# A change to a kernel

A Trainium2 kernel in raw Bass. Each change is traced through the code before it is run; then its result is given, and at the end why.

## The inputs

From the reference program:

~~~python
D_MODEL = 2048
BATCH = 1
SEQ = 256
DEPTH = 1
N_Q_HEADS = 16
N_KV_HEADS = 4
Q_GROUP = N_Q_HEADS // N_KV_HEADS
HEAD_DIM = 128
WINDOW = 128
BLOCK = 128
ATTN_WIDTH = N_Q_HEADS * HEAD_DIM
KV_WIDTH = N_KV_HEADS * HEAD_DIM
SSM_WIDTH = D_MODEL // 2
SSM_GROUP = 16
SSM_GROUPS = SSM_WIDTH // SSM_GROUP
SSM_STATE = 64
DT_MIN = 1e-3
DT_MAX = 1e-1
PEER_HEADS = 8
N_KEYS = 128
N_EXPERTS = N_KEYS * N_KEYS
PEER_QDIM = 256
PEER_HALF = PEER_QDIM // 2
PEER_TOPK = 16
PEER_TOKEN_BLOCK = 128
RMS_EPS = 1e-6
IN_WIDTH = ATTN_WIDTH + 2 * KV_WIDTH + SSM_WIDTH + 2 * D_MODEL
IN_SPLITS = (ATTN_WIDTH, ATTN_WIDTH + KV_WIDTH, ATTN_WIDTH + 2 * KV_WIDTH,
             ATTN_WIDTH + 2 * KV_WIDTH + SSM_WIDTH,
             ATTN_WIDTH + 2 * KV_WIDTH + SSM_WIDTH + D_MODEL)
MIX_WIDTH = D_MODEL
ATTN_WIDTH_2 = MIX_WIDTH // 2
REC_WIDTH = MIX_WIDTH - ATTN_WIDTH_2
N_ATTN_HEADS = 8
V_HEAD_DIM = ATTN_WIDTH_2 // N_ATTN_HEADS
QK_NOPE_DIM = 128
QK_ROPE_DIM = 64
Q_BLOCK = 128
def setup_inputs(seed=0):
    out = dict(first_inputs(seed))
    for name, value in second_inputs(seed + 1).items():
        if name != "x":
            out[name + "_2"] = value
    return out
def setup_inputs(seed=0):
    import zlib
    import numpy as np
    out = dict(_drawn_inputs(seed))
    spreads = {}
    factors = {'mix_norm_g': 3.569,
     'q_norm_g': 6.414,
     'k_norm_g': 6.442,
     'attn_sink': 3.943,
     'ssm_a_re': 64.0,
     'q_norm_g_2': 2.703,
     'k_head_norm_g_2': 2.68,
     'b_rgate_2': 6.192,
     'b_igate_2': 2.901,
     'ffn_norm_g_2': 7.547,
     'ssm_b_re': 2.902,
     'ssm_b_im': 2.893,
     'ssm_c_re': 2.805,
     'ssm_c_im': 2.923,
     'ffn_norm_g': 4.398,
     'conv_b_2': 3.257,
     'attn_out_norm_g_2': 2.903,
     'rec_out_norm_g_2': 2.909}
    for name, (base, spread) in spreads.items():
        noise = np.random.default_rng([zlib.crc32(name.encode()), seed]).standard_normal(out[name].shape)
        drawn = base * np.exp(spread * noise) if base else spread * noise
        out[name] = __import__('jax').numpy.asarray(drawn.astype(out[name].dtype))
    for name, factor in factors.items():
        out[name] = (out[name] * factor).astype(out[name].dtype)
    return out
~~~

## The kernel

This version passes the check below. Parts that the changes do not touch are left out, as marked.

~~~python
from contextlib import ExitStack
import numpy as np
import concourse.bass as bass
from concourse import mybir
F32 = mybir.dt.float32
I32 = mybir.dt.int32
U32 = mybir.dt.uint32
ALU = mybir.AluOpType
ACT = mybir.ActivationFunctionType
AX = mybir.AxisListType.X
ds = bass.ds
P = 128
T = 256
NT = T // P
D = 2048
KD = D // P
SLOTS = 8
SLOT = 2048
KS = 4
EPS = 1e-6
ROUND = 12582912.0
TWO_PI_BELOW = float(np.nextafter(np.float32(2 * np.pi), np.float32(0)))
HUGE = 1e30
NQ, NKV, HD, WINDOW = 16, 4, 128, 128
GQ = NQ // NKV
SSM_W = 1024
SSM_K = SSM_W // P
PAIRS = 4
NKEY, TOPK, PH = 128, 16, 8
UNITS = NT * PH
TOK_G = P // TOPK
GRP = P // TOK_G
RING = 8
GATHERS = 2 * UNITS * TOPK
DENSE = 32
SKIP = 32768
Q_LORA, KV_LORA, ROPE, NH2 = 512, 256, 64, 8
NOPE = 128
QKD = NOPE + ROPE
W_C = Q_LORA + KV_LORA + ROPE
REC = 1024
CONV = 4
LRU_C = 8.0
ROPE_THETA = 10000.0
PI_A, PI_B = 6.28125, 0.0019340515136718750
PI_C = float(2 * np.pi - PI_A - PI_B)
R_U, R_QKV, R_GATE, R_GLU, R_AO, R_WO, R_PQ = 0, 1, 4, 8, 10, 12, 14
R_IN2, R_MID, R_WO2, R_PQ2 = 16, 19, 20, 22
B_U, B_QKV, B_GLU, B_AO, B_WO, B_PQ = 0, 1, 8, 12, 14, 16
# ... lines 50 to 62 stand in the diff
    def add(self, ins):
        ins.then_inc(self.sem, 1)
        self.n += 1
        return self.n
    def wait(self, upto=None):
        upto = self.n if upto is None else upto
        if upto:
            self.eng.wait_ge(self.sem, upto)
    def link(self, ins):
        self.add(ins)
        self.wait()
    def clear(self):
        self.wait()
        self.eng.sem_clear(self.sem)
        self.n = 0
def down_place(u, k):
    return TOPK + (u - 1) * 2 * TOPK + 2 * k + 1 if u else k
def up_place(u, g):
    return TOPK + u * 2 * TOPK + 2 * g if u < UNITS - 1 else GATHERS - TOPK + g
def quarter_at(n):
    return min(4 + max(n - TOPK, 0) * 3 // 2, 4 * DENSE)
def turned_at(n):
    u, g = divmod(n, GRP)
    return 2 * u + g // 8 if u and g % 8 == 7 and 2 * u + g // 8 < UNITS else None
GATE_T = 8
GATE_N = P // GATE_T
GATE_AT = {101 + 2 * i: i for i in range(GATE_N)} | {136 + 2 * i: GATE_N + i for i in range(GATE_N)}
FIRST_UP = 169
# ... lines 91 to 97 stand in the diff
        def sb(name, cols, dt=F32):
            return ctx.enter_context(nc.sbuf_tensor(name, [P, cols], dt))
        def sem(name):
            return ctx.enter_context(nc.semaphore(name))
        wring = sb("wring", SLOTS * SLOT)
        big = sb("big", SLOTS * SLOT)
        xs = sb("xs", NT * D)
        hs = sb("hs", NT * D)
        ht = sb("ht", KD * T)
        sc = sb("sc", 7168)
        cn = sb("cn", 912)
        wslot = wring[:, :].rearrange("p (s c) -> p s c", s=SLOTS)
        gslot = big[:, :].rearrange("p (s c) -> p s c", s=SLOTS)
        x = xs[:, :].rearrange("p (t c) -> p t c", t=NT)
        h = hs[:, :].rearrange("p (t c) -> p t c", t=NT)
        hT = ht[:, :].rearrange("p (k n) -> p k n", k=KD)
        uT = hs[:, 0:2048].rearrange("p (k n) -> p k n", k=SSM_K)
        yT = hs[:, 2048:4096].rearrange("p (k n) -> p k n", k=SSM_K)
        proj = big[:, 0:14336].rearrange("p (t c) -> p t c", t=NT)
        C_K, C_V, C_GA, C_GB = 2048, 2560, 3072, 5120
        ident = cn[:, 0:128]
        iota_t = cn[:, 128:384]
        mask_b = cn[:, 384:386]
        mask_c = cn[:, 416:544]
        quarter = cn[:, 544:546]
        nslope = cn[:, 546:562]
        sink = cn[:, 562:578]
        nsink = cn[:, 578:594]
        ssm_d = cn[:, 594:602]
        stat = cn[:, 602:634]
        iota16 = cn[:, 128:144]
        ones_c = cn[:, 636:637]
        par = cn[:, 640:752]
        tok_mod = cn[:, 752:760]
        tok_div = cn[:, 760:776]
        col_mask = cn[:, 776:904].rearrange("p (r c) -> p r c", r=4)
        row_a = cn[:, 904:912]
        psum = [ctx.enter_context(nc.psum_tensor(f"bank{i}", [P, 512], F32)) for i in range(8)]
        dense_bank = psum[0:4]
        tb = psum[4:6]
        mb = psum[6:8]
        x_loaded = sem("x_loaded")
        small_loaded = sem("small_loaded")
        wfull = [sem(f"wfull{b}") for b in range(SLOTS)]
        wused = [sem(f"wused{b}") for b in range(SLOTS)]
# ... lines 143 to 268 left out
        gain = sc[:, 0:D]
# ... lines 270 to 277 left out
        two = lambda r: sc[:, r[0]:r[1]].rearrange("p (c n) -> p c n", c=2)
        bre_e, bim_e, z_in, z_out, zi_e, phase, whole = map(two, (rA, rB, rZI, rZ, rE, rF, rR))
        states = (two(rD), two(rD2))
        b_pad = sc[:, rBP[0]:rBP[1]].rearrange("p (d a q f c) -> p d a q f c", d=2, a=2, q=PAIRS, f=2)
        b_t = sc[:, rBT[0]:rBT[1]].rearrange("p (d a n) -> p d a n", d=2, a=2)
        q_and_d = lambda s: (s // 4 * 2 + s % 2, s // 2 % 2)
        c_t = sc[:, rCT[0]:rCT[1]].rearrange("p (d a n) -> p d a n", d=2, a=2)
        c_p = sc[:, rCP[0]:rCP[1]].rearrange("p (j d q c) -> p j d q c", j=2, d=2, q=PAIRS)
        prm = sc[:, rPR[0]:rPR[1]].rearrange("p (j n) -> p j n", j=4)
# ... lines 287 to 289 left out
        pw = [sc[0:64, i * 128:(i + 1) * 128] for i in range(14)]
        step2 = sc[0:64, 1800:1802]
        (rQK, rSQ, rGQ, rQT, rVN, rDI, rS, rPT, rSM) = cut(0, [1280, 1280, 640, 1280, 256, 512, 768, 512, 64])
        qk = sc[:, rQK[0]:rQK[1]].rearrange("p (t j c) -> p t j c", t=NT, j=GQ + 1)
        qk_sq = sc[:, rSQ[0]:rSQ[1]]
        g_qk = sc[:, rGQ[0]:rGQ[1]].rearrange("p (j c) -> p j c", j=GQ + 1)
        qkT = sc[:, rQT[0]:rQT[1]].rearrange("p (j n) -> p j n", j=GQ + 1)
        v_sb = sc[:, rVN[0]:rVN[1]].rearrange("p (t c) -> p t c", t=NT)
        dist = sc[:, rDI[0]:rDI[1]].rearrange("p (t n) -> p t n", t=NT)
        NB = 3
        prob = sc[:, rS[0]:rS[1]].rearrange("p (i n) -> p i n", i=NB)
        probT = sc[:, rPT[0]:rPT[1]].rearrange("p (i k n) -> p i k n", i=2, k=NT)
        sm = sc[:, rSM[0]:rSM[1]]
# ... lines 303 to 308 left out
        dense_w = wring[:, 0:DENSE * T].rearrange("p (r n) -> p r n", r=DENSE)
# ... lines 310 to 313 left out
        hot_a = wring[:, 9216:9216 + GATE_T * DENSE].rearrange("p (n c) -> p n c", n=GATE_T)
        (rW2, rCA, rCB, rV, rIF, rTP, rPF, rIU, rPU, rP2, rIX, rIM, rGT, rSS, rAC, rGE, rWT, rWR, rDI2, rUI, rGM, rTM,
         rSL, rBL, rDO, rON, rTR, rCH, rRW, rRC, rHT, rKF, rKU, rFL) = cut(0, [256, 256, 256, 32, 32, 32, 32, 32, 16, 32, 16, 16, 32, 8, 32, 32, 16, 128, 256, 256,
                                  256, 768, 768, 1024, 2048, 128, 128, 1, 128, 4, DENSE, DENSE, DENSE, 16])
        assert rFL[1] <= 7168
        sub = lambda r: sc[:, r[0]:r[1]]
        usub = lambda r: sc[:, r[0]:r[1]].bitcast(U32)
        d_idx, u_idx, gate_m = usub(rDI2), usub(rUI), sub(rGM)
        tok_sel = sub(rTM).rearrange("p (t a n) -> p t a n", t=NT, a=3)
# ... lines 323 to 350 left out
        th_g, rr_g, ii_g = (sc[:, 2048 * i:2048 * (i + 1)] for i in range(3))
        k3 = lambda t: t.rearrange("p (k n) -> p k n", k=8)
        sq_g = big[:, 8832:10880]
        par_rows = sc[0:80, 6144:6272]
# ... lines 355 to 357 left out
        kn2 = sc[:, 0:2048].rearrange("p (t h c) -> p t h c", t=NT, h=NH2)
        krh = sc[:, 2048:3072].rearrange("p (t h c) -> p t h c", t=NT, h=NH2)
        qr2 = sc[:, 3072:4096].rearrange("p (t h c) -> p t h c", t=NT, h=NH2)
        qk2_sq = big[:, 1664:1664 + 3072]
        rope_t = big[:, 1664:1664 + 1024].rearrange("p (i t h c) -> p i t h c", i=2, t=NT, h=NH2)
        heads = (sc[:, 4096:6144], big[:, 1664:3712])
# ... lines 364 to 370 left out
        prob2 = (sc[:, 6144:6144 + W_S], sc[:, 6656:6656 + W_S])
# ... lines 372 to 380 left out
        w_ukv = a["w_ukv_2"][0].rearrange("(k p) n -> p k n", p=P)
        w_out2 = a["w_out_2"][0].rearrange("(k p) n -> p k n", p=P)
        w_in = a["w_in"][0].rearrange("(k p) n -> p k n", p=P)
        w_ao = a["w_attn_o"][0].rearrange("(k p) n -> p k n", p=P)
        w_ga = a["glu_w_a"][0].rearrange("(k p) n -> p k n", p=P)
        w_gb = a["glu_w_b"][0].rearrange("(k p) n -> p k n", p=P)
        w_out = a["w_out"][0].rearrange("(k p) n -> p k n", p=P)
        block = ctx.enter_context(nc.Block())
        @block.sync
        def _(sp):
            def fill(b, src, r):
                if not (isinstance(r, int) and r == 0):
                    sp.wait_ge(wused[b], uses(b, r))
                n = src.shape[1] * src.shape[2]
                dst = wslot[:, b, 0:n].rearrange("p (k n) -> p k n", k=src.shape[1])
                sp.dma_start(dst, src).then_inc(wfull[b], 16)
            def fill_round(w, r, col):
                for b in range(SLOTS):
                    k = (b % 4) * KS
                    fill(b, w[:, k:k + KS, ds(col + (b // 4) * 512, 512)], r)
            for t in range(NT):
                sp.dma_start(x[:, t, :], a["x"][0, t * P:(t + 1) * P, :]).then_inc(x_loaded, 16)
            fill_round(w_in, R_U, 3072)
            with sp.Fori(0, 3) as i:
                fill_round(w_in, i + R_QKV, i * 1024)
            with sp.Fori(0, 4) as i:
                fill_round(w_in, i + R_GATE, i * 1024 + 4096)
            with sp.Fori(0, 2) as i:
                for b in range(SLOTS):
                    w = w_ga if b % 4 < 2 else w_gb
                    k = (b % 2) * KS
                    fill(b, w[:, k:k + KS, ds(i * 1024 + (b // 4) * 512, 512)], i + R_GLU)
            with sp.Fori(0, 2) as i:
                fill_round(w_ao, i + R_AO, i * 1024)
            with sp.Fori(0, 2) as i:
                fill_round(w_out, i + R_WO, i * 1024)
            def query_weights(r_pq, w):
                for i in range(CHUNKS):
                    b, r = query_slot(i, r_pq)
                    sp.wait_ge(wused[b], r)
                    sp.dma_start(wslot[:, b, :], w[i]).then_inc(wfull[b], 16)
            query_weights(R_PQ, a["peer_w_query"])
            def dense_experts(layer, r_pq, down_t, up_t):
                sp.wait_ge(pop_dve, 5 * layer + 5)
                for r in range(DENSE):
# ... lines 426 to 432 stand in the diff
                for m in range(DENSE):
                    b, n = m % 2, layer * DENSE + m
                    if m < 2:
                        sp.wait_ge(sdn_used, (layer + 1) * DENSE)
                    else:
                        sp.wait_ge(sup_used, n - 1)
                    for j in range(4):
                        c, r = divmod(4 * m + j, DENSE)
                        key = sp.value_load(dense_u[0:1, r:r + 1], min_val=0, max_val=NKEY - 1)
                        sp.dma_start(sup[:, b, j, :], up_t[c][ds(key, 1)].rearrange("r p c -> (r p) c")).then_inc(
                            sup_full[b], 16)
                sp.wait_ge(sup_used, DENSE * (layer + 1))
            dense_experts(0, R_PQ, a["dense_down"], a["dense_up"])
            for r in range(3):
                for b in range(SLOTS):
                    k, g = (b % 4) * KS, b // 4
                    lo, hi = ((0, 512), (512, W_C))[g] if r == 0 else (W_C + (2 * r - 2 + g) * 512,
                                                                     W_C + (2 * r - 1 + g) * 512)
                    fill(b, w_in2[:, k:k + KS, lo:hi], R_IN2 + r)
            for b in range(3):
                fill(b, w_uq[:, :, b * 512:(b + 1) * 512], R_MID)
            for b in range(4):
                fill(3 + b, w_ukv[:, :, b * 512:(b + 1) * 512], R_MID)
            sp.wait_ge(wused[7], R_MID)
            sp.sem_inc(wfull[7], 16)
            for r, k0 in ((0, 8), (1, 0)):
                for b in range(SLOTS):
                    k = k0 + (b % 2) * KS
                    fill(b, w_out2[:, k:k + KS, (b // 2) * 512:(b // 2 + 1) * 512], R_WO2 + r)
            query_weights(R_PQ2, a["peer_w_q_2"])
            dense_experts(1, R_PQ2, a["dense_down_2"], a["dense_up_2"])
            sp.wait_ge(x_dense, 16)
            sp.wait_ge(x_rows, 48)
            sp.dma_start(out[0, 0:P, :], x[:, 0, :]).then_inc(out_done, 16)
            for j in range(4):
                sp.wait_ge(x_rows, 48 + 4 * (j + 1))
                sp.dma_start(out[0, P + 32 * j:P + 32 * j + 32, :],
                             x[32 * j:32 * j + 32, 1, :]).then_inc(out_done, 16)
            sp.wait_ge(out_done, 16 * 5)
        @block.gpsimd
        def _(pool):
            st = Steps(pool, pls)
            st.add(pool.memset(ident, 0.0))
            st.add(pool.memset(cn[:, 384:546], 0.0))
            st.add(pool.memset(big[:, 16128:16384], 0.0))
            st.add(pool.memset(ones_c, 1.0))
            st.wait()
            st.add(pool.affine_select(out=ident, in_=ident, compare_op=ALU.not_equal, fill=1.0, base=0,
                                      pattern=[[-1, P]], channel_multiplier=1))
            st.link(pool.iota(iota_t, pattern=[[1, T]], base=0, channel_multiplier=0,
                             allow_small_or_imprecise_dtypes=True))
            for half in range(2):
                rows = slice(64 * half, 64 * half + 64)
                st.link(pool.memset(mask_b[rows, half:half + 1], 1.0))
                of_half = mask_c[rows, :].rearrange("p (q f c) -> p q f c", q=PAIRS, f=2)[:, :, half, :]
                st.link(pool.memset(of_half, 1.0))
            st.add(pool.memset(quarter[:, 1:2], 0.25))
            for i in range(NQ):
                st.add(pool.memset(nslope[:, i:i + 1], -float(2.0 ** (-8.0 * (i + 1) / NQ))))
            st.wait()
            pool.sem_inc(consts_ready, 1)
            with pool.Fori(0, SSM_K) as k:
                pool.wait_ge(bc_loaded, k * BC + BC)
                pool.wait_ge(bt_done, k + 1)
                for d in range(2):
                    for part in range(2):
                        pool.tensor_tensor(
                            b_pad[:, d, part], b_st[:, part, d].unsqueeze(2).broadcast_to([P, PAIRS, 2, 16]),
                            mask_b.unsqueeze(1).unsqueeze(3).broadcast_to([P, PAIRS, 2, 16]),
                            ALU.mult).then_inc(bpad_ready, 1)
            pool.wait_ge(y_evac, SSM_K + 1)
            st.link(pool.iota(dist, pattern=[[P, NT], [-1, T]], base=0, channel_multiplier=1,
# ... lines 505 to 511 left out
            def slot_free(layer, m):
# ... lines 513 to 519 left out
                if m < TOPK:
                    pool.wait_ge(dots_done, layer * UNITS * TOPK + m + 1)
                elif m >= GATHERS - TOPK:
                    pool.wait_ge(up_used, layer * UNITS * GRP + m - (GATHERS - TOPK) + (UNITS - 1) * GRP + 1)
                elif (m - TOPK) % 2 == 0:
                    pool.wait_ge(up_used, layer * UNITS * GRP + (m - TOPK) // 2 + 1)
                else:
                    pool.wait_ge(dots_done, layer * UNITS * TOPK + TOPK + (m - TOPK) // 2 + 1)
# ... lines 528 to 542 left out
            def gathers(layer, down, up):
                base = layer * UNITS
                for u in range(UNITS + 1):
                    for k in range(TOPK):
# ... lines 547 to 551 left out
                        if u < UNITS:
                            if k == 0:
                                pool.wait_ge(stage_ready, base + u + 1)
                            i = u * TOPK + k
# ... lines 556 to 573 left out
        def _(pe):
            def dense_slot(b, r, lhs, used, kt=KD, w_cols=512):
# ... lines 576 to 579 left out
                pe.wait_ge(wfull[b], uses(b, r) * 16 + 16)
# ... lines 581 to 586 left out
                mm.then_inc(wused[b], 1)
            def dense_slot_T(b, r, rhs, used):
# ... lines 589 to 591 left out
                pe.wait_ge(wfull[b], uses(b, r) * 16 + 16)
# ... lines 593 to 598 left out
                mm.then_inc(wused[b], 1)
# ... lines 600 to 681 left out
            def glu_part(b, r, used, kk):
# ... lines 683 to 691 left out
                if kk == KS - 1:
                    mm.then_inc(wused[b], 1)
# ... lines 694 to 774 left out
            def list_product(layer):
                pe.wait_ge(pop_dve, 5 * layer + 4)
                pe.matmul(tb[1][:, P:P + DENSE], ones_m, sub(rHT), start=True, stop=True).then_inc(pop_pe, 1)
            def turn_early(n):
                pe.wait_ge(spread_ready, n + 1)
                pe.matmul(tb[0][:, 256:256 + GRP], sub(rCA)[:, 0:P], tok_div, start=True, stop=True).then_inc(turned, 1)
            def query_chunk(layer, r_pq, b_pq, i):
                b, r = query_slot(i, r_pq)
                pe.wait_ge(pair_evac[i % 4 // 2], 2 * b_pq + (2 * (i // 4) + i % 2 - 1 if i >= 4 else 0))
                pe.wait_ge(wfull[b], 16 * r + 16)
                for part in range(4):
# ... lines 786 to 788 left out
                    if part == 3:
                        mm.then_inc(wused[b], 1)
# ... lines 791 to 808 left out
            def peer_scores(layer, r_pq, b_pq):
                transpose_tiles(h, h_ready, 2 + 4 * layer)
                pe.wait_ge(tb_evac, batches[0])
                for i in range(CHUNKS):
                    query_chunk(layer, r_pq, b_pq, i)
                key_scores(layer, b_pq, CHUNKS - 1)
                pe.wait_ge(sk_evac, CHUNKS * (layer + 1))
            def down_quarter(layer, i):
                r, part = divmod(i, 4)
                bank = dense_out[r // 2 % 2]
                if part == 0:
                    pe.wait_ge(sdn_full[r % 2], 16 * (layer * (DENSE // 2) + r // 2 + 1))
                    if r % 2 == 0 and r >= 4:
                        pe.wait_ge(dd_evac, layer * (DENSE // 2) + r // 2 - 1)
# ... lines 823 to 827 left out
            def up_part(layer, i):
                c, r = divmod(i, DENSE)
                m = i // 4
                if i == 0:
                    pe.wait_ge(dd_evac, (layer + 1) * (DENSE // 2))
# ... lines 833 to 835 left out
                if r % 4 == 0:
                    pe.wait_ge(sup_full[m % 2], 64 * (layer * (DENSE // 2) + m // 2 + 1))
                for t in range(NT):
                    mm = pe.matmul(dense_out[t][:, :], dense_w[:, r, t * P:(t + 1) * P], sup[:, m % 2, r % 4, :],
                                   start=(r == 0), stop=(r == DENSE - 1))
                if r % 4 == 3:
                    mm.then_inc(sup_used, 1)
            def turn_indices(n):
                pe.wait_ge(spread_ready, n + 1)
                pe.matmul(turn_bank[:, 0:GRP], sub(rCA)[:, 0:P], tok_div, start=True, stop=True).then_inc(turned, 1)
# ... lines 846 to 848 left out
            def turn_selections(layer, t):
# ... lines 850 to 852 left out
                for j in range(3):
                    tr = pe.transpose(gate_bank[:, j * P:(j + 1) * P], tok_sel[:, t, j, :], ident)
                tr.then_inc(sel_done, 1)
            def dense_gates(layer, hb):
                n, bank = layer * NT * GATE_N + hb, dense_out[hb // 2 % 2]
                pe.wait_ge(hot_ready, 2 * n + 2)
                if hb == 0:
                    pe.wait_ge(dd_evac, (layer + 1) * (DENSE // 2))
# ... lines 861 to 929 left out
            for b in range(SLOTS):
                dense_slot(b, R_IN2, hT, 2 * B_IN2, w_cols=512 if b < 4 else W_C - 512)
            for b in range(SLOTS):
                dense_slot_T(b, R_IN2 + 1, hT, 2 * (B_IN2 + 1))
            for b in range(SLOTS):
                if b == 4:
                    lru_gates()
                dense_slot_T(b, R_IN2 + 2, hT, 2 * (B_IN2 + 2))
# ... lines 938 to 948 left out
            for b in range(7):
                pair = b % 2
                pe.wait_ge(pair_evac[pair], 2 * (B_UQ + b // 2))
                pe.wait_ge(wfull[b], 16 * (uses(b, R_MID) + 1))
# ... lines 953 to 957 left out
                mm.then_inc(wused[b], 1)
            pe.sem_inc(wused[7], 1)
# ... lines 960 to 1016 left out
        def _(act):
# ... lines 1018 to 1063 left out
            for g in range(2):
                act.wait_ge(wused[4 * g + 3], R_U + 1)
# ... lines 1066 to 1069 left out
            def dense_evac(r, g, dest, col, n=512):
                act.wait_ge(wused[4 * g + 3], uses(4 * g + 3, r) + 1)
# ... lines 1072 to 1114 left out
            def attention_head(j, g, r, used):
# ... lines 1116 to 1143 left out
                act.wait_ge(wused[4 * g + 3], r + 1)
# ... lines 1145 to 1152 left out
            def peer_soft(u, b):
                act.wait_ge(topk_v, u + 1)
                act.activation(sub(rGT)[:, b * TOPK:(b + 1) * TOPK], sub(rTP)[:, b * TOPK:(b + 1) * TOPK], ACT.Exp,
                               bias=sub(rSS)[:, b:b + 1], accum_out=sub(rSS)[:, 2 + b:3 + b]).then_inc(topk_e, 1)
            def peer_head(layer, g, keys, r_pq, gain_after):
# ... lines 1158 to 1167 left out
                for i in range(CHUNKS):
                    b, r = query_slot(i, r_pq)
                    act.wait_ge(wused[b], r + 1)
# ... lines 1171 to 1179 left out
            def dense_gelu(layer, p):
                act.wait_ge(sdn_used, layer * DENSE + 2 * p + 2)
                act.activation(dense_w[:, 2 * p:2 * p + 2, :].rearrange("p r n -> p (r n)"), dense_out[p % 2][:, :],
                               ACT.Gelu).then_inc(dd_evac, 1)
            def second_one_hots(layer, hb):
# ... lines 1185 to 1190 left out
                i2, gate, minus = ([row[:, c + i:c + i + 1] for i in range(GATE_T)]
                                   for row in (selT[:, t, 1], selT[:, t, 2], tok_sel[:, t, 0]))
# ... lines 1193 to 1204 left out
            def row_gelu(n, b):
                act.wait_ge(dots_done, (n + 1) * TOPK)
                act.activation(sub(rGE)[:, b * TOPK:(b + 1) * TOPK], sub(rAC)[:, b * TOPK:(b + 1) * TOPK],
                               ACT.Gelu).then_inc(gelu_ready, 1)
            def peer_units(layer):
                base = layer * UNITS
                for u in range(UNITS):
                    for k in range(TOPK):
                        n, ahead = u * TOPK + k, 2 * u + k // 8
# ... lines 1214 to 1249 left out
            for g in range(2):
                n = 512 if g == 0 else W_C - 512
                dense_evac(R_IN2, g, c2, g * 512, n)
            act.wait_ge(c_msq, 1)
            act.activation(stat[:, 20:24], stat[:, 16:20], ACT.Sqrt).then_inc(c_rms, 1)
            def evac_T(r, g, dst):
                act.wait_ge(wused[4 * g + 3], uses(4 * g + 3, r) + 1)
# ... lines 1257 to 1260 left out
            evac_T(R_IN2 + 1, 0, xrT)
            evac_T(R_IN2 + 1, 1, xrT)
            evac_T(R_IN2 + 2, 0, ygT)
# ... lines 1264 to 1277 left out
            evac_T(R_IN2 + 2, 1, ygT)
# ... lines 1279 to 1292 left out
            def up_evac(b):
                act.wait_ge(wused[b], uses(b, R_MID) + 1)
# ... lines 1295 to 1344 left out
        def _(v):
# ... lines 1346 to 1367 left out
            bcast = lambda i: step2.unsqueeze(2).broadcast_to([64, 2, 64])
# ... lines 1369 to 1409 left out
            def ssm_tile(k):
# ... lines 1411 to 1413 left out
                v.tensor_tensor(c_t.rearrange("p d a n -> p (d a) n"),
                                mb[0][:, :].rearrange("p (j n) -> p j n", j=4),
                                mask_c.unsqueeze(1).broadcast_to([P, 4, P]), ALU.mult).then_inc(ct_evac, 1)
                v.wait_ge(ct_evac, k + 1)
                f = [prm[:, 2 + j, :].rearrange("p (d n) -> p d n", d=2)[:, :, ds(k * 4, 4)]
                     .unsqueeze(3).broadcast_to([P, 2, PAIRS, 32]) for j in range(2)]
                c = [c_t[:, :, j, :].rearrange("p d (q c) -> p d q c", q=PAIRS) for j in range(2)]
                t4 = [sc[:, r[0] + 256 * j:r[0] + 256 * (j + 1)] for r in (rA, rB) for j in range(2)]
# ... lines 1422 to 1431 left out
                for s in range(8):
                    q, d = q_and_d(s)
                    zr_e = states[s % 2]
                    both = lambda t: t.unsqueeze(1).broadcast_to([P, 2, T])
                    e = direction(rot[:, s % 2], d)
                    radius = prm[:, 0, ds(k * 4 + (d * 32 + q), 1)].broadcast_to([P, T])
# ... lines 1438 to 1471 left out
            st.add(v.tensor_reduce(tok_mod, ident.rearrange("p (g i) -> p i g", i=TOK_G), AX, ALU.add))
            st.add(v.tensor_reduce(tok_div, ident.rearrange("p (g i) -> p g i", i=TOK_G), AX, ALU.add))
            st.add(v.tensor_reduce(row_a, ident.rearrange("p (i k) -> p i k", k=TOPK), AX, ALU.add))
# ... lines 1475 to 1491 left out
            def attention_head(j, g, r, used):
# ... lines 1493 to 1497 left out
                st.link(v.tensor_reduce(sm[:, 0:10], qk_sq.rearrange("p (r c) -> p r c", c=HD), AX, ALU.add))
# ... lines 1499 to 1501 left out
                st.link(v.tensor_tensor(rows, rows, sm[:, 30:40].unsqueeze(2).broadcast_to([P, 10, HD]), ALU.mult))
                v.tensor_tensor(qk, qk, g_qk.unsqueeze(1).broadcast_to([P, NT, GQ + 1, HD]),
                                ALU.mult).then_inc(qk_ready, 1)
                def logits(u):
# ... lines 1506 to 1511 left out
                    st.link(v.tensor_reduce(sm[:, 40:41], prob[:, u % NB, :], AX, ALU.max, negate=True))
# ... lines 1513 to 1521 left out
                for u in range(UA):
                    if u >= 2:
                        take_o(u - 2)
                    if u == 4:
                        v.wait_ge(wused[4 * g + 1], r + 1)
# ... lines 1527 to 1547 left out
            with v.Fori(0, 2) as i:
                for g in range(2):
                    v.wait_ge(wused[4 * g + 3], i + R_AO + 1)
# ... lines 1551 to 1562 left out
            def add_to_x(r):
                with v.Fori(0, 2) as i:
                    for g in range(2):
                        v.wait_ge(wused[4 * g + 3], i + r + 1)
# ... lines 1567 to 1573 left out
            def choose_keys(layer, u, s):
                val, iu = sub(rV), usub(rIU)
                src, alt = kscore[:, u * 256 + s * P:u * 256 + (s + 1) * P], sub(rW2)[:, s * P:(s + 1) * P]
# ... lines 1577 to 1584 left out
            def square_scores(layer, part):
                some = slice(4 * part, 4 * part + 4)
                v.wait_ge(sk_evac, CHUNKS * layer + 4 * part + 4)
                for t in range(NT):
                    ins = v.scalar_tensor_tensor(squares[:, t, some], first_scores[:, t, some], 0.0,
                                                 first_scores[:, t, some], ALU.max, ALU.mult)
                ins.then_inc(pop_dve, 1)
            def rank_keys(layer):
                rank, col = sub(rRC)[:, 0:1], sub(rRC)[:, 1:2]
                more, tied = sub(rCA)[:, 0:P], sub(rCA)[:, P:2 * P]
                v.wait_ge(pop_pe, 3 * layer + 1)
                v.tensor_copy(pop, tb[0][:, 0:P]).then_inc(pop_dve, 1)
                v.wait_ge(pop_pe, 3 * layer + 2)
                st.link(v.tensor_copy(col, tb[1][:, 0:1]))
                st.add(v.tensor_scalar(more, pop, col, None, ALU.is_gt))
                st.link(v.scalar_tensor_tensor(tied, pop, col, below, ALU.is_equal, ALU.mult))
                st.link(v.tensor_tensor(more, more, tied, ALU.add))
                st.link(v.tensor_reduce(rank, more, AX, ALU.add))
                v.tensor_scalar(sub(rHT), iota_t[:, 0:DENSE], rank, chan, ALU.is_equal, ALU.mult).then_inc(pop_dve, 1)
            def list_keys(layer):
                v.wait_ge(pop_pe, 3 * layer + 3)
                st.add(v.tensor_copy(dense_keys, tb[1][:, P:P + DENSE]))
                st.link(v.tensor_copy(dense_u, tb[1][:, P:P + DENSE]))
                v.sem_inc(pop_dve, 1)
            def choose_pairs(u):
                val, cand = sub(rV), sub(rCA)
                b = u % 2
                c3 = cand.rearrange("p (a b) -> p a b", a=TOPK)
                st.link(v.tensor_tensor(c3, val[:, 0:16].unsqueeze(2).broadcast_to([P, 16, 16]),
                                        val[:, 16:32].unsqueeze(1).broadcast_to([P, 16, 16]), ALU.add))
                top = sub(rTP)[:, b * TOPK:(b + 1) * TOPK]
                pos = usub(rPU)
                st.link(v.max(top[:, 0:8], cand))
                st.add(v.max_index(pos[:, 0:8], top[:, 0:8], cand))
                st.link(v.match_replace(sub(rCB), top[:, 0:8], cand, -HUGE))
                st.link(v.max(top[:, 8:16], sub(rCB)))
                v.tensor_scalar(sub(rSS)[:, b:b + 1], top[:, 0:1], -1.0, None, ALU.mult).then_inc(topk_v, 1)
                st.link(v.max_index(pos[:, 8:16], top[:, 8:16], sub(rCB)))
            def decode(unit, u):
                b, t, hd = u % 2, u // PH, u % PH
                iu, p2, pos = usub(rIU), usub(rP2), usub(rPU)
                cols = slice(hd * TOPK, (hd + 1) * TOPK)
                mine = slice(u * TOPK, (u + 1) * TOPK)
                st.add(v.tensor_scalar(p2[:, 0:16], pos, 4, None, ALU.logical_shift_right))
# ... lines 1629 to 1642 stand in the diff
                st.link(v.tensor_tensor(match, tok_sel[:, t, 0, cols].unsqueeze(2).broadcast_to([P, TOPK, DENSE]),
                                        dense_keys.unsqueeze(1).broadcast_to([P, TOPK, DENSE]), ALU.is_equal))
                st.link(v.tensor_reduce(sub(rFL), match, AX, ALU.max))
                st.link(v.scalar_tensor_tensor(sub(rIM), sub(rFL), float(SKIP), sub(rIX), ALU.mult, ALU.add))
                v.tensor_copy(d_idx[:, mine], sub(rIM)).then_inc(stage_ready, 1)
                v.tensor_tensor(sub(rCA)[:, 0:P].rearrange("p (i k) -> p i k", i=TOK_G),
                                sub(rIM).unsqueeze(1).broadcast_to([P, TOK_G, TOPK]),
                                tok_mod.unsqueeze(2).broadcast_to([P, TOK_G, TOPK]),
                                ALU.mult).then_inc(spread_ready, 1)
                v.wait_ge(topk_e, unit + 1)
                st.link(v.reciprocal(sub(rSS)[:, 4 + b:5 + b], sub(rSS)[:, 2 + b:3 + b]))
                gate = tok_sel[:, t, 2, cols]
                st.link(v.tensor_scalar(gate, sub(rGT)[:, b * TOPK:(b + 1) * TOPK], sub(rSS)[:, 4 + b:5 + b], None,
                                        ALU.mult))
                st.link(v.tensor_scalar(sub(rFL), sub(rFL), -1.0, 1.0, ALU.mult, ALU.add))
                st.link(v.tensor_tensor(gate_m[:, mine], sub(rFL), gate, ALU.mult))
            def collect(unit, u):
                v.wait_ge(turned, unit + 1)
                rows = tb[0][:, 256:256 + GRP] if u < 2 else turn_bank[:, 0:GRP]
                v.tensor_copy(u_idx[:, u * GRP:(u + 1) * GRP], rows).then_inc(stage_t_ready, 1)
            def row_dot(layer, u, k):
                m, n = down_place(u, k), (layer * UNITS + u) * TOPK + k
                if n:
                    v.wait_ge(dots_done, n)
                v.wait_ge(row_full[m % RING], 16 * (layer * (GATHERS // RING) + m // RING + 1))
                i = u % 2 * TOPK + k
                v.tensor_tensor_reduce(dot_out, gslot[:, m % RING, :], h[:, u // PH, :], 1.0, 0.0, ALU.mult, ALU.add,
                                       sub(rAC)[:, i:i + 1]).then_inc(dots_done, 1)
            def spread_weights(n, u):
                b = u % 2
                v.wait_ge(gelu_ready, n + 1)
                st.link(v.tensor_tensor(sub(rWT), gate_m[:, u * TOPK:(u + 1) * TOPK],
                                        sub(rGE)[:, b * TOPK:(b + 1) * TOPK], ALU.mult))
                v.tensor_tensor(sub(rWR).rearrange("p (i k) -> p i k", i=TOK_G),
                                sub(rWT).unsqueeze(1).broadcast_to([P, TOK_G, TOPK]),
                                tok_mod.unsqueeze(2).broadcast_to([P, TOK_G, TOPK]),
                                ALU.mult).then_inc(wrep_ready, 1)
            def weight_blocks(n, u):
                if n >= 2:
                    v.wait_ge(up_used, (n - 1) * GRP)
                v.wait_ge(v_done, n + 1)
                v.tensor_tensor(
                    w_blocks[:, u % 2].rearrange("p (q r) c -> p q r c", q=4),
                    turn_bank[:, GRP:2 * GRP].rearrange("p (q r) -> p q r", q=4).unsqueeze(3)
                    .broadcast_to([P, 4, 4, 32]),
                    col_mask.unsqueeze(1).broadcast_to([P, 4, 4, 32]), ALU.mult).then_inc(stat_ready, 1)
# ... lines 1689 to 1696 left out
            def add_dense(layer, c):
                v.wait_ge(sup_used, layer * DENSE + (c + 1) * (DENSE // 4))
# ... lines 1699 to 1703 left out
            def take_selections(layer, t):
                v.wait_ge(sel_done, layer * NT + t + 1)
                v.tensor_scalar(tok_sel[:, t, 0, :], gate_bank[:, 2 * P:3 * P], -1.0, None, ALU.mult).then_inc(sel_ready, 1)
                v.tensor_copy(selT[:, t].rearrange("p a n -> p (a n)"), gate_bank[:, 0:3 * P]).then_inc(sel_ready, 1)
            def first_one_hots(layer, hb):
# ... lines 1709 to 1714 left out
                v.tensor_tensor(hot_a, selT[:, t, 0, c:c + GATE_T].unsqueeze(2).broadcast_to([P, GATE_T, DENSE]),
                                dense_keys.unsqueeze(1).broadcast_to([P, GATE_T, DENSE]),
                                ALU.is_equal).then_inc(hot_ready, 1)
            def take_gates(layer, b):
                v.wait_ge(gate_done, layer * GRP + b + 1)
                if b == 0:
                    v.wait_ge(dd_evac, (layer + 1) * (DENSE // 2))
                w = dense_w[:, :, b * 16:(b + 1) * 16]
                v.tensor_tensor(w, gate_bank[:, 0:16 * DENSE].rearrange("p (n r) -> p r n", r=DENSE), w,
                                ALU.mult).then_inc(gate_evac, 1)
            def peer_units(layer):
# ... lines 1726 to 1740 left out
                for u in range(UNITS + 1):
                    for k in range(TOPK):
                        n = u * TOPK + k
# ... lines 1744 to 1770 left out
                        for c in range(4):
                            if up_part_at(n - 1) < DENSE * (c + 1) <= up_part_at(n):
# ... lines 1773 to 1814 left out
            for g in range(2):
                v.wait_ge(pair_evac[g], 2 * B_IN2 + 2)
            junk = big[:, 12928:13440]
            for t in range(NT):
                for g, (lo, hi) in enumerate(((0, Q_LORA), (Q_LORA, Q_LORA + KV_LORA))):
                    n = hi - lo
                    st.link(v.tensor_tensor_reduce(junk[:, 0:n], c2[:, t, lo:hi], c2[:, t, lo:hi], 1.0, 0.0,
                                                   ALU.mult, ALU.add, stat[:, 12 + 2 * t + g:13 + 2 * t + g]))
                    ins = v.tensor_scalar(stat[:, 16 + 2 * t + g:17 + 2 * t + g],
                                          stat[:, 12 + 2 * t + g:13 + 2 * t + g], 1.0 / n, EPS, ALU.mult, ALU.add)
                    if t == 1 and g == 1:
                        ins.then_inc(c_msq, 1)
                    else:
                        st.link(ins)
            v.wait_ge(c_rms, 1)
            st.link(v.reciprocal(stat[:, 12:16], stat[:, 20:24]))
            for t in range(NT):
                for g, (lo, hi) in enumerate(((0, Q_LORA), (Q_LORA, Q_LORA + KV_LORA))):
                    st.add(v.scalar_tensor_tensor(c2[:, t, lo:hi], c2[:, t, lo:hi],
                                                  stat[:, 12 + 2 * t + g:13 + 2 * t + g], (g_cq, g_ckv)[g],
                                                  ALU.mult, ALU.mult))
            st.wait()
            v.sem_inc(c_ready, 1)
            for g in range(2):
                v.wait_ge(pair_evac[g], 2 * B_IN2 + 4)
            for k in range(8):
                st.add(v.tensor_scalar(xcT[:, k, :], xrT[:, k, :], conv_w[:, 24 + k:25 + k], conv_b[:, k:k + 1],
                                       ALU.mult, ALU.add))
            for j in (2, 1, 0):
                back = CONV - 1 - j
                for k in range(8):
                    st.wait(st.n - 7)
                    st.add(v.scalar_tensor_tensor(xcT[:, k, back:T], xrT[:, k, 0:T - back],
                                                  conv_w[:, 8 * j + k:8 * j + k + 1], xcT[:, k, back:T],
                                                  ALU.mult, ALU.add))
            st.wait()
            v.sem_inc(xc_ready, 1)
            v.wait_ge(lru_act, 16)
            st.link(v.tensor_tensor(sq_g, rr_g, rr_g, ALU.mult))
            v.scalar_tensor_tensor(th_g, sq_g, 1.0, th_g, ALU.add, ALU.mult).then_inc(lru_dve, 1)
            st.link(v.tensor_tensor(ii_g, ii_g, hs[:, 2048:4096], ALU.mult))
            v.wait_ge(lru_act, 17)
            st.link(v.tensor_tensor(ii_g, ii_g, th_g, ALU.mult))
            for k in range(8):
                st.add(v.tensor_tensor_scan(k3(th_g)[:, k, :], k3(rr_g)[:, k, :], k3(ii_g)[:, k, :], 0.0,
                                            ALU.mult, ALU.add))
            st.wait()
            v.wait_ge(lru_act, 18)
            v.wait_ge(wused[7], R_IN2 + 3)
            st.link(v.tensor_tensor(recT, th_g, big[:, 3712:5760], ALU.mult))
            def gain_branch(xT, sq, n):
                v.tensor_tensor(sq, xT, xT, ALU.mult).then_inc(sq_ready, 1)
                v.wait_ge(sq_ready, n + 1)
                v.tensor_tensor(k3(xT), k3(xT), g_mix[:, 8 - 8 * n:16 - 8 * n].unsqueeze(2).broadcast_to([P, 8, T]),
                                ALU.mult).then_inc(mixed_ready, 1)
            def branch_mean(n):
                v.wait_ge(sums_done, 2 * n + 1)
                v.tensor_scalar(stat[:, 24 + 2 * n:26 + 2 * n], mb[0][:, 0:2], 1.0 / REC, EPS, ALU.mult,
                                ALU.add).then_inc(sums_done, 1)
            def branch_rs(n):
                v.wait_ge(branch_rms, n + 1)
                st.link(v.reciprocal(stat[:, 24 + 2 * n:26 + 2 * n], stat[:, 28 + 2 * n:30 + 2 * n]))
            def branch_to_x(n, c):
                v.wait_ge(wused[2 * c + 1], uses(2 * c + 1, R_WO2) + n + 1)
                for t in range(NT):
                    xc = x[:, t, c * 512:(c + 1) * 512]
                    v.scalar_tensor_tensor(xc, dense_bank[2 * (c % 2) + t][:, :],
                                           stat[:, 24 + 2 * n + t:25 + 2 * n + t], xc, ALU.mult,
                                           ALU.add).then_inc(pair_evac[c % 2], 1)
            gain_branch(recT, rec_sq, 0)
            v.wait_ge(pair_evac[0], 2 * B_WO2)
            v.wait_ge(pair_evac[1], 2 * B_WO2)
            branch_mean(0)
            q2f = big[:, 5760:8832]
            rope_k = c2[:, :, Q_LORA + KV_LORA:W_C]
            st.add(v.tensor_tensor(krr, rope_k, rope_k, ALU.mult))
            st.link(v.tensor_tensor(krg, rope_k, g_kh[:, NOPE:QKD].unsqueeze(1).broadcast_to([P, NT, ROPE]), ALU.mult))
            st.link(v.tensor_tensor(qk2_sq, q2f, q2f, ALU.mult))
            st.link(v.tensor_reduce(msq2[:, 0:16], qk2_sq.rearrange("p (r c) -> p r c", c=QKD), AX, ALU.add))
            kn_raw = kv2[:, :, :, 0:NOPE]
            sq4 = qk2_sq[:, 0:2048].rearrange("p (t h c) -> p t h c", t=NT, h=NH2)
            st.link(v.tensor_tensor(sq4, kn_raw, kn_raw, ALU.mult))
            st.add(v.tensor_reduce(msq2[:, 16:32], qk2_sq[:, 0:2048].rearrange("p (r c) -> p r c", c=NOPE), AX,
                                   ALU.add))
            st.link(v.tensor_reduce(msq2[:, 32:34], krr, AX, ALU.add))
            mk = msq2[:, 16:32].rearrange("p (t h) -> p t h", t=NT)
            st.link(v.tensor_tensor(mk, mk, msq2[:, 32:34].unsqueeze(2).broadcast_to([P, NT, NH2]), ALU.add))
            v.tensor_scalar(msq2[:, 0:32], msq2[:, 0:32], 1.0 / QKD, EPS, ALU.mult, ALU.add).then_inc(qk2_msq, 1)
            v.wait_ge(qk2_rms, 1)
            st.add(v.tensor_scalar(g_qh, g_qh, float(QKD ** -0.5), None, ALU.mult))
            st.link(v.reciprocal(rs2, rms2))
            q_rows = q2.rearrange("p t h c -> p (t h) c")
            st.link(v.tensor_tensor(q_rows, q_rows, rs2[:, 0:16].unsqueeze(2).broadcast_to([P, 16, QKD]), ALU.mult))
            kn_rows = kn2.rearrange("p t h c -> p (t h) c")
            kn_src = kn_raw.rearrange("p t h c -> p (t h) c")
            st.link(v.tensor_tensor(kn_rows, kn_src, rs2[:, 16:32].unsqueeze(2).broadcast_to([P, 16, NOPE]), ALU.mult))
            st.add(v.tensor_tensor(q_rows, q_rows, g_qh.unsqueeze(1).broadcast_to([P, 16, QKD]), ALU.mult))
            st.link(v.tensor_tensor(kn_rows, kn_rows, g_kh[:, 0:NOPE].unsqueeze(1).broadcast_to([P, 16, NOPE]),
# ... lines 1913 to 1917 left out
            sin4, cos4 = (trig[:, i].unsqueeze(2).broadcast_to([P, NT, NH2, half]) for i in range(2))
# ... lines 1919 to 1929 left out
            v.tensor_tensor(krh, krr.unsqueeze(2).broadcast_to([P, NT, NH2, ROPE]),
                            rs2[:, 16:32].rearrange("p (t h) -> p t h", t=NT).unsqueeze(3)
                            .broadcast_to([P, NT, NH2, ROPE]), ALU.mult).then_inc(qk2_ready, 1)
# ... lines 1933 to 1938 left out
            with v.Fori(0, NH2 // 2) as i2:
                for e in range(2):
# ... lines 1941 to 1943 left out
                    for t, (lo, hi) in enumerate(tile_keys):
                        ins = v.tensor_reduce(att[e][0][:, t:t + 1], prob2[e][:, lo:hi], AX, ALU.max, negate=True)
# ... lines 1946 to 1996 left out
~~~

## The check

Each version is built for the chip and then run in the instruction-level simulator with its race detector on. The run must end, and the outputs must be finite and agree with the reference within bounds. A version can fail by a data race, a semaphore race, a deadlock, NaN or inf, wrong values, a read of memory that it has not written, or a refusal by the build. The simulator fills memory that was never written with NaN and refuses most reads of bytes that still belong to an earlier tile.

## Change 1, to the kernel above

~~~diff
--- before.py
+++ after.py
@@ -50,13 +50,13 @@
 B_IN2, B_UQ, B_WO2, B_PQ2 = 20, 23, 27, 31
 BC = 128
 CHUNKS = 2 * PH
-QUERY_SLOTS = (0, 1, 2, 3, 6, 7)
-MORE_USES = (1, 1, 1, 1, -2, -2, 0, 0)
+QUERY_SLOTS = (0, 1, 2, 3)
+MORE_USES = (2, 2, 2, 2, -2, -2, -2, -2)
 def uses(b, r):
     return r + MORE_USES[b] if isinstance(r, int) and r >= R_IN2 else r
 def query_slot(i, r_pq):
-    b = QUERY_SLOTS[i % 6]
-    return b, uses(b, r_pq) + i // 6
+    b = QUERY_SLOTS[i % 4]
+    return b, uses(b, r_pq) + i // 4
 class Steps:
     def __init__(self, eng, sem):
         self.eng, self.sem, self.n = eng, sem, 0
@@ -91,7 +91,7 @@
 def gate_batch_at(n):
     return GATE_AT.get(n)
 def up_part_at(n):
-    return min(max(n - FIRST_UP, 0) * 3 // 2, 4 * DENSE)
+    return min(max(n - FIRST_UP, 0) * 4 // 3, 4 * DENSE)
 def two_blocks(nc, a, out):
     ctx = ExitStack()
     with ctx:
@@ -426,7 +426,7 @@
                     b, n = r % 2, layer * DENSE + r
                     key = sp.value_load(dense_u[0:1, r:r + 1], min_val=0, max_val=NKEY - 1)
                     if r < 2:
-                        sp.wait_ge(wused[6 + b], r_pq + 2)
+                        sp.wait_ge(wused[6 + b], uses(6 + b, r_pq))
                     else:
                         sp.wait_ge(sdn_used, n - 1)
                     sp.dma_start(sdn[:, b, :], down_t[ds(key, 1)].rearrange("r p c -> (r p) c")).then_inc(sdn_full[b], 16)
@@ -1629,14 +1629,14 @@
                 st.add(v.tensor_scalar(p2[:, 16:32], pos, 15, None, ALU.bitwise_and))
                 st.link(v.tensor_copy(sub(rIF), iu))
                 st.link(v.tensor_copy(sub(rPF), p2))
-                for s in range(2):
-                    hot = sub((rW2, rCB)[s]).rearrange("p (a b) -> p a b", a=TOPK)
-                    st.link(v.tensor_tensor(
-                        hot, sub(rPF)[:, 16 * s:16 * s + 16].unsqueeze(2).broadcast_to([P, 16, 16]),
-                        iota16.unsqueeze(1).broadcast_to([P, 16, 16]), ALU.is_equal))
-                    st.link(v.tensor_tensor(
-                        hot, hot, sub(rIF)[:, 16 * s:16 * s + 16].unsqueeze(1).broadcast_to([P, 16, 16]), ALU.mult))
-                    st.link(v.tensor_reduce(tok_sel[:, t, s, cols], hot, AX, ALU.add))
+                hot = sc[:, rW2[0]:rCA[1]].rearrange("p (a b) -> p a b", a=2 * TOPK)
+                st.link(v.tensor_tensor(hot, sub(rPF).unsqueeze(2).broadcast_to([P, 2 * TOPK, 16]),
+                                        iota16.unsqueeze(1).broadcast_to([P, 2 * TOPK, 16]), ALU.is_equal))
+                hot = hot.rearrange("p (s a) b -> p s a b", s=2)
+                st.link(v.tensor_tensor(
+                    hot, hot, sub(rIF).rearrange("p (s b) -> p s b", s=2).unsqueeze(2).broadcast_to([P, 2, TOPK, 16]),
+                    ALU.mult))
+                st.link(v.tensor_reduce(tok_sel[:, t, 0:2, cols], hot, AX, ALU.add))
                 st.link(v.scalar_tensor_tensor(sub(rIX), tok_sel[:, t, 0, cols], float(NKEY), tok_sel[:, t, 1, cols],
                                                ALU.mult, ALU.add))
                 match = sc[:, rW2[0]:rCA[1]].rearrange("p (k r) -> p k r", k=TOPK)
~~~

### Trace

1. The hunks in order.
   - `QUERY_SLOTS` goes from six slots to (0, 1, 2, 3). `MORE_USES` goes from (1,1,1,1,-2,-2,0,0) to (2,2,2,2,-2,-2,-2,-2). `query_slot` uses modulus 4. These touch every `wfull`/`wused` count from R_IN2 on.
   - `up_part_at` changes slope from 3/2 to 4/3, which moves the places of `up_part` and `add_dense`.
   - The wait before the first two `sdn` fills goes from `wused[6 + b] >= r_pq + 2` to `uses(6 + b, r_pq)`.
   - `decode` replaces two 256-column passes over rW2 and rCB by one 512-column pass over rW2..rCA, writing `tok_sel[:, t, 0:2, cols]`.

2. Does the new slot table agree with the use counts? CHUNKS = 16.
   - Before, slots 0-3 had three chunks each and slots 6 and 7 had two. Rounds 14 and 15 stand for two nominal uses, so the offsets were +1 and 0, and -2 for the unused slots 4 and 5.
   - Now chunks i = 0, 4, 8, 12 go to slot 0, and likewise for slots 1-3: four uses each, offset +2. Slots 4-7 have none, offset -2.
   - Layer 0, slot 0: r = 14, 15, 16, 17. SP waits `wused[b], r`, PE waits `wfull[b], 16 * r + 16`, ACT waits `wused[b], r + 1`. Middle chunk i = 6: slot 2, r = 15. Last chunk i = 15: slot 3, r = 17, leaving `wused[3]` at 18 = uses(3, 16).
   - Layer 1, slot 0: uses(0, 22) = 24, which is 18 plus three R_IN2 rounds, one R_MID and two R_WO2.
   - The table is consistent wherever `uses` is called.

3. Which waits name a slot whose offset changed but do not go through `uses`? Loop counters in `Fori` are all below R_IN2, where the offset is not applied. After R_IN2, two printed waits remain on slot 7: `sp.wait_ge(wused[7], R_MID)` in the SP block, and `v.wait_ge(wused[7], R_IN2 + 3)` in the vector block. Both numbers are 19. Slot 7's offset was 0 and is now -2, so each must be counted.

4. Counting `wused[7]`.
   - Rounds R_U 1, QKV 3, GATE 4, GLU 2, AO 2, WO 2 give 14. Each PE use adds one: `mm.then_inc(wused[b], 1)`, and in `glu_part` only at `kk == KS - 1`.
   - The old query chunks 5 and 11 on slot 7 raised it to 16. The new table sends none there, so it stays 14.
   - The fill for R_IN2 waits uses(7, 16) = 14, which is met. Three R_IN2 rounds bring 17.
   - PE then runs `for b in range(7)` for R_MID, skipping slot 7, and does `pe.sem_inc(wused[7], 1)`: 18. In the old version the same places gave 19 and then 20.

5. Can SP pass `sp.wait_ge(wused[7], R_MID)`, that is 19?
   - The most reached before the WO2 rounds is 18. The next increment is the PE product on slot 7 at R_WO2.
   - That product needs weights from the loop `fill(b, w_out2[...], R_WO2 + r)`, which stands after this wait in SP's program.
   - `wfull[7]` is then 17 * 16 = 272. The next `sp.sem_inc(wfull[7], 16)` also stands behind the wait. A product at R_WO2 that takes the `uses(b, r) * 16 + 16` wait needs 18 * 16 + 16 = 304.
   - The PE lines for R_WO2 are left out, but no printed line lifts `wused[7]` from 18 to 19 without that fill. SP stops for ever.

6. Does the vector wait stop too? `v.wait_ge(wused[7], R_IN2 + 3)` also needs 19. It stands before `recT` is formed and before `gain_branch(recT, rec_sq, 0)`, whose `mixed_ready` marks the input of the first WO2 products. At 17 or 18 the vector engine halts as well. It no longer means "R_IN2 + 2 done": 17 would mean that. Two queues are thus blocked on the same missing two uses.

7. Could layer 0 fail earlier, through the `sdn` fills?
   - Now b = 0 and 1 wait `wused[6]` and `wused[7]` for uses(.., 14) = 14: all earlier products on those slots done, and no later chunk reads them. The old 16 could never be met, so this part follows the table.
   - `sp.wait_ge(pop_dve, 5 * layer + 5)` precedes it too. Layer 1's value is uses(6, 22) = 20 = 14 + 3 + 1 + 2.
   - The extra chunks in slots 0-3 share bytes with `dense_w`. ACT writes those only in `dense_gelu`, after `sdn_used`, which PE raises in `down_quarter`; the vector's `take_gates` waits `dd_evac`. The DMA for the last chunk landed before PE's `wfull` wait.

8. Shapes in `decode`.
   - The `cut` list begins rW2, rCA, rCB with 256 each, so rW2[0]:rCA[1] is 512 columns, and a = 32 gives b = 16. `sub(rPF)` is 32 wide and broadcasts to [P, 32, 16].
   - The split (s a) gives [P, 2, 16, 16]. rIF as (2, 16), unsqueezed at dim 2, matches it with three free dims, as the `b_pad` product already has.
   - The reduce yields [P, 2, 16] into `tok_sel[:, t, 0:2, cols]`.
   - The products are joined by `st.link`, whose wait is one of the cures that the Trainium skill's Vector page names for a same-engine read after write.

9. Is rCA still needed when `hot` overwrites it?
   - `cand` is read by `v.max`, `max_index` and `match_replace`, each of which is waited on by a later `st.link` in `choose_pairs`.
   - PE reads rCA in `turn_early` for the previous unit; `choose_pairs` already writes rCA before `decode` does, so the new write adds no earlier exposure. `match` covers the same 512 columns afterwards.
   - rCB is simply no longer written here.

10. `up_part_at`: n = 169 gives 0; n = 217 gives 64; n = 265 gives 96 * 4 // 3 = 128. The printed loops run to u = 16, so n reaches 271, and all four `add_dense` crossings (32, 64, 96, 128) occur inside. PE's placing of the parts is left out, so nothing is concluded from it. The last gate batch sits at 166, before FIRST_UP.

11. Weighing. Layer 0's query, dense and decode changes trace cleanly. Between the layers, slot 7's count falls two short while two waits still hold the literal 19. The SP wait can be met only by a product whose weights SP loads after it, and the vector wait guards that product's input. This is independent of timing. The forecast is a hang in the second block, around the R_MID fills, on every schedule.

Verdict before the run: it deadlocks (chance of passing: 3 in 100).

### Result

The version deadlocked.

~~~text
DeadlockException: Deadlock detected!
simulate(): machine quiescent with 46 timeline(s) still parked — deadlock:
  core 0 I-15064: parked on SemWait { wait: SyncWait { sync_type: semaphore, id: 249, ant_name: Some("branch_squared"), wait_mode: sem_ge_imm, wait_value: Some(1), wait_reg: None }, receive_overhead_ns: 29 }
  core 0 I-20221: parked on SemWait { wait: SyncWait { sync_type: semaphore, id: 250, ant_name: Some("branch_sums"), wait_mode: sem_ge_imm, wait_value: Some(2), wait_reg: None }, receive_overhead_ns: 8 }
[cut]
~~~

## Trying a fix

Steps 4 to 6 found it. The message parks branch_squared at 1 and branch_sums at 2, likely sq_ready and sums_done, fed after v.wait_ge(wused[7], R_IN2 + 3). Both literal 19s must become 17 through uses, since MORE_USES now gives slot 7 an offset of -2.

~~~diff
--- before.py
+++ after.py
@@ -454,5 +454,5 @@
             for b in range(4):
                 fill(3 + b, w_ukv[:, :, b * 512:(b + 1) * 512], R_MID)
-            sp.wait_ge(wused[7], R_MID)
+            sp.wait_ge(wused[7], uses(7, R_MID))
             sp.sem_inc(wfull[7], 16)
             for r, k0 in ((0, 8), (1, 0)):
@@ -1861,5 +1861,5 @@
             st.wait()
             v.wait_ge(lru_act, 18)
-            v.wait_ge(wused[7], R_IN2 + 3)
+            v.wait_ge(wused[7], uses(7, R_IN2 + 3))
             st.link(v.tensor_tensor(recT, th_g, big[:, 3712:5760], ALU.mult))
             def gain_branch(xT, sq, n):
~~~

Both waits now ask for 17, which the third R_IN2 product on slot 7 supplies. The sem_inc by PE gives 18, matching uses(7, R_WO2), and wfull[7] reaches 288 before the WO2 fill brings 304. Layer 1 starts sdn at 20 on slots 6 and 7. The remaining risk is another literal count in a left-out line, or a late race in the second expert layer that the deadlock hid; the printed counts agree. Chance of passing: 88 in 100.

The patched version passed the check.

The pass confirms that the two recounted waits end the deadlock; it does not test either hunk alone, and the patched version was not run on a chip. The patch cures the fault, adds no order and gives up no part of the change. The reading of the message's two names as `sq_ready` and `sums_done` was a guess at left-out declarations, marked "likely". The printed part of the message names neither wait on `wused[7]`; that these two waits stop comes from the count and from the passing patch. No printed line shows another place to mend.

## Why change 1 failed

The deciding rule comes from the code: `wait_ge` passes only once the semaphore has reached its count, so that count must be reachable by increments that do not themselves depend on the wait having passed. The passing kernel held the same literal lines, protected by slot 7's offset of 0: 16 + 3 = 19. A chip would hang as well: the Trainium skill's page on hangs lists unsatisfiable semaphore waits as a cause.

The trace in hindsight. The forecast was right, and by the right cause. Step 4 decided it by counting `wused[7]` as 14, 17, 18, and step 5 set 18 against the literal 19. Recounted, these hold, as do 272 and 304 for `wfull[7]`, and 24 for slot 0 in layer 1.

Step 5's next increment and step 6's first WO2 products rest partly on left-out PE lines, as does step 7's `sdn_used`. The pass of the patched version, which keeps the `sdn` wait, the `decode` pass and the 4/3 slope, settles the doubts of steps 7 to 10 for the simulator only. Step 1 says too much with "every" count from R_IN2 on: slots 4 and 5 keep their offset of -2, so their counts do not change. The forecast does not rest on this.

To carry over. When a change redistributes uses among ring slots and corrects the counts in a helper such as `uses`, search for every wait on those semaphores that writes the round number directly, and recount each against the new uses.
